# A change to a kernel

A Trainium2 kernel in raw Bass. Each change is traced through the code before it is run; then its result is given, and at the end why.

## The inputs

From the reference program:

~~~python
D_MODEL = 1024
BATCH = 1
SEQ = 512
DEPTH = 1
D_MIX = D_MODEL
D_LRU = D_MIX // 2
LRU_HEADS = 8
LRU_HEAD_DIM = D_LRU // LRU_HEADS
CONV_WIDTH = 4
LRU_C = 8.0
D_FOURIER = D_MIX - D_LRU
FOURIER_GROUPS = 4
FOURIER_GROUP_DIM = D_FOURIER // FOURIER_GROUPS
D_IN_PROJ = 2 * D_LRU + D_FOURIER
N_EXPERTS = 16
CAPACITY_FACTOR = 2
D_FF_EXPERT = 2 * D_MODEL
EPS = 1e-6
CHUNK = 64
LEFT_CHUNKS = 8
BAND_CHUNKS = LEFT_CHUNKS + 1
BAND = BAND_CHUNKS * CHUNK
N_HEADS = 8
HEAD_DIM = 64
ATTN_WIDTH = N_HEADS * HEAD_DIM
MAX_REL = 128
N_REL = CHUNK + MAX_REL
ATTN_SCALE = 1.0 / math.sqrt(HEAD_DIM)
NEG_INF = -1e30
SSM_WIDTH = 512
SSM_GROUP = 16
SSM_GROUPS = SSM_WIDTH // SSM_GROUP
SSM_STATE = 64
DT_MIN = 0.001
DT_MAX = 0.1
NORM_EPS = 1e-6
IN_COLS = 4 * ATTN_WIDTH + 2 * SSM_WIDTH + 2 * D_MODEL
SPLITS = list(np.cumsum([ATTN_WIDTH, ATTN_WIDTH, ATTN_WIDTH, ATTN_WIDTH, SSM_WIDTH, SSM_WIDTH, D_MODEL])[:])
_drawn_inputs = setup_inputs
def setup_inputs(seed=0):
    out = dict(first_inputs(seed))
    for name, value in second_inputs(seed + 1).items():
        if name != "x":
            out[name + "_2"] = value
    return out
def setup_inputs(seed=0):
    import zlib
    import numpy as np
    out = dict(_drawn_inputs(seed))
    spreads = {}
    factors = {'norm1_g': 3.136,
     'conv_b': 2.914,
     'lru_ba_f': 8.0,
     'lru_bx_f': 8.0,
     'lru_ba_b': 8.0,
     'lru_bx_b': 8.0,
     'norm2_g': 3.665,
     'normf_g': 2.712,
     'norm_gain_2': 8.0,
     'rel_bias_2': 8.0,
     'ssm_a_re_2': 64.0,
     'ssm_a_im_2': 64.0,
     'ssm_log_dt_2': 64.0,
     'ssm_b_re_2': 64.0,
     'ssm_b_im_2': 64.0,
     'ssm_c_re_2': 64.0,
     'ssm_c_im_2': 64.0,
     'b_glu_2': 53.947,
     'gate_bias_2': 40.359,
     'final_gain_2': 7.792}
    for name, (base, spread) in spreads.items():
        noise = np.random.default_rng([zlib.crc32(name.encode()), seed]).standard_normal(out[name].shape)
        drawn = base * np.exp(spread * noise) if base else spread * noise
        out[name] = __import__('jax').numpy.asarray(drawn.astype(out[name].dtype))
    for name, factor in factors.items():
        out[name] = (out[name] * factor).astype(out[name].dtype)
    return out
~~~

## The kernel

This version passes the check below. Parts that the changes do not touch are left out, as marked.

~~~python
from contextlib import ExitStack
import numpy as np
import concourse.bass as bass
from concourse import mybir
f32, f32r = mybir.dt.float32, mybir.dt.float32r
ALU = mybir.AluOpType
ACT = mybir.ActivationFunctionType
AX = mybir.AxisListType.X
P = 128
S = 512
D = 1024
TT = S // P
KT = D // P
LRU = D // 2
CT = LRU // P
CONV = 4
CONV_LEFT = CONV // 2
NE = 16
CAP = 2 * S // NE
FF = 2 * D
EPS = 1e-6
# ... lines 22 to 41 left out
UNIT = 2048
RING = 12
RING2 = 3
B1_UNITS = 12
WIDE = 2 * UNIT
E_UNITS = 12
WIDE_RING = RING // 2
EARLY = 3
MOE_RING = WIDE_RING + EARLY
TURN = 3
# ... lines 52 to 55 left out
SLOT8_BACK = 18
MOE_END = B1_UNITS + NE * E_UNITS
# ... lines 58 to 64 stand in the diff
    NCOLS += _w
NCST = 3 * P + CAP + CG
HALF = S // 2
# ... lines 68 to 70 left out
class Jobs:
    def __init__(self, bank_full, unit_used):
        self.bank_full, self.unit_used = bank_full, unit_used
        self.uses, self.told, self.of, self.turn = [0] * 8, [0] * 8, {}, 0
    def add(self, name, bank=None, unit=None):
# ... lines 76 to 87 left out
    def before(self, name):
        return self.of[name][1]
    def end(self, name):
        return self.of[name][2]
def build(nc, x, cols_d, cst_d, wbd_d, w_in, dft_s, w_out, w_gate, w_up, w_down, gf_d, w_in2, relp,
          bc_d, w_glu, w_ao, w_so, w_out2, gfin_d, out, u_dram, y_dram, x_dram, l_dram):
    with ExitStack() as ctx:
        base = (nc.sbuf_base + 31) // 32 * 32
        ends = {}
        def area(name, off, *shape, parts=P, dtype=f32):
            n = int(np.prod(shape))
            assert off >= 0 and off + n <= SBUF, (name, off + n)
            ends[name] = off + -(-n // 8) * 8
            v = nc.alloc_sbuf_tensor_at(name, [P, n], dtype, offset=base + 4 * off)[0:parts, :]
            if len(shape) == 1:
                return v
            letters = "abcd"[:len(shape)]
            return v.rearrange(f"p ({' '.join(letters)}) -> p {' '.join(letters)}",
                               **dict(zip(letters[1:], shape[1:])))
        def area_r(name, off, *shape):
            return area(name, off, *shape, dtype=f32r)
        def flat(v):
            return v.rearrange("p a b -> p (a b)")
# ... lines 111 to 113 left out
        xres = area("xres", RING * UNIT, TT, D)
        nrm = area("nrm", ends["xres"], TT, D)
        hT = area("hT", ends["nrm"], KT, S)
        hT_hi = area_r("hT_hi", ends["nrm"], KT, S)
        hT_lo = area_r("hT_lo", ends["xres"], KT, S)
        added, turned_rows = nrm, xres
        hT_lo2 = area_r("hT_lo2", RING * UNIT, KT, S)
        extra = area("extra", ends["xres"], WIDE)
        cols = area("cols", ends["hT"], NCOLS)
        cst = area("cst", ends["cols"], NCST)
        stat = area("stat", ends["cst"], 64)
# ... lines 125 to 131 stand in the diff
            return cols[:, COL[name] + i:COL[name] + i + n]
        mixT = area("mixT", Z, 2 * CT, S)
# ... lines 134 to 147 left out
        aff = area("aff", Z, TT, NE + 2)
        posT = area("posT", ends["aff"], TT, NE + 2)
        sel = area("sel", ends["posT"], TT, CAP)
        gsel = area("gsel", ends["sel"], TT, 2, CAP)
        gselT = area("gselT", ends["gsel"], TT, P)
        xinT = area("xinT", ends["gselT"], KT, CAP)
        xg = area("xg", ends["xinT"], 512)
        th = area("th", ends["xg"], 2, 512)
        act = area("act", ends["th"], 2, 512)
        actT = area("actT", ends["act"], KT, P)
        eo = area("eo", ends["actT"], 512)
        score = area("score", ends["xg"], S, parts=NE)
        top = area("top", ends["score"], 8, parts=NE)
        taken = area("taken", ends["top"], S, parts=NE)
        rank = area("rank", ends["taken"], S, parts=NE)
# ... lines 163 to 168 stand in the diff
        qT = area("qT", 0 * UNIT, CT, S)
        kT = area("kT", 1 * UNIT, CT, S)
        v_s = area("v_s", 2 * UNIT, TT, LRU)
# ... lines 172 to 205 left out
        gfb = area("gfb", ends[f"early{EARLY - 2}"], D)
# ... lines 207 to 216 left out
        yT = qT
# ... lines 218 to 224 left out
        bank = [ctx.enter_context(nc.psum_tensor(f"bank{b}", [P, 512], f32)) for b in range(8)]
        def sem(name):
            return ctx.enter_context(nc.semaphore(name))
# ... lines 228 to 230 left out
        unit_used = sem("unit_used")
# ... lines 232 to 234 left out
        bank_full = [sem(f"bank_full{b}") for b in range(8)]
        bank_read = [sem(f"bank_read{b}") for b in range(8)]
        x_in = [sem(f"x_in{t}") for t in range(TT)]
        cols_in, cst_in, gf_in, rel_in = sem("cols_in"), sem("cst_in"), sem("gf_in"), sem("rel_in")
        bc_in, gfin_in = sem("bc_in"), sem("gfin_in")
        dve_step, act_step, pool_step = sem("dve_step"), sem("act_step"), sem("pool_step")
        square_sum, root_mean, normed = sem("square_sum"), sem("root_mean"), sem("normed")
# ... lines 242 to 248 left out
        soft_in, aff_ready, pos_ready = (
            sem("soft_in"), sem("aff_ready"), sem("pos_ready"))
        nearly, sel_ready, gsel_ready, tanh_ready, act_ready = (
            sem("nearly"), sem("sel_ready"), sem("gsel_ready"), sem("tanh_ready"), sem("act_ready"))
        u_out, u_in, y_out, y_in = sem("u_out"), sem("u_in"), sem("y_out"), sem("y_in")
        l_out, toep_in = sem("l_out"), sem("toep_in")
        prep_in, prep_exp, prep_sin, sin_arg = (
            sem("prep_in"), sem("prep_exp"), sem("prep_sin"), sem("sin_arg"))
        wext_ready, wc_ready, pw_ready, states_ready = (
            sem("wext_ready"), sem("wc_ready"), sem("pw_ready"), sem("states_ready"))
        bbd_ready, ygelu_in, ytanh, y_ready = (
            sem("bbd_ready"), sem("ygelu_in"), sem("ytanh"), sem("y_ready"))
        max_ready, exp_ready, prob_ready = sem("max_ready"), sem("exp_ready"), sem("prob_ready")
        th_ready, glu_ready, merged = sem("th_ready"), sem("glu_ready"), sem("merged")
# ... lines 263 to 268 stand in the diff
        order_b1 = [("in", 0), ("in", 1), ("in", 2), ("in", 3), ("lru", 0), ("in", 4), ("in", 5), ("lru", 1), ("in", 6),
                    ("in", 7), ("lru", 2), ("in", 8)] + [("four", c) for c in range(2)] + [("mid", 0)] + [
            ("in", 9), ("in", 10), ("lru", 3)] + [("mix", g) for g in range(CT)] + [("in", 11)]
        W_LRU, W_DFT = 5, 6
        jobs.turn = 0
        in_units = (0, 1, 2, 3, 4, 7)
# ... lines 275 to 297 left out
        jobs.uses[0] += 2
        jobs.told[0] += 2
        moe_uses, moe_told = list(jobs.uses), list(jobs.told)
# ... lines 301 to 311 stand in the diff
            jobs.add(f"proj{n}", unit=M + n // 2 if n % 2 else None)
        for u in range(2):
# ... lines 314 to 354 left out
        def full(eng, name):
            eng.wait_ge(*jobs.end(name))
# ... lines 357 to 363 left out
        def place(n):
# ... lines 365 to 368 left out
        def loaded(eng, unit):
# ... lines 370 to 372 left out
            else:
                n = loads_b1[s] + B2_SLOTS[:unit - MOE_END + 1].count(s)
            eng.wait_ge(ring_full[s], 16 * n)
        def view(unit, inner):
# ... lines 377 to 383 stand in the diff
        def hi_of(unit):
            if unit >= M:
# ... lines 386 to 412 left out
        def _(sp):
# ... lines 414 to 463 left out
            with sp.Fori(0, NE // TURN) as i:
                for r in range(TURN):
                    for m in range(E_UNITS):
                        n = (r + 1) * E_UNITS + m
                        sp.wait_ge(unit_used, i * (TURN * E_UNITS) + (B1_UNITS + n - MOE_RING + 1))
# ... lines 469 to 471 left out
            order = [8, 9, 0, 1, 2, 3, 4, 5, 6, 7, 10, 11] + list(range(12, 20))
            for u, c in enumerate(order):
                load(MOE_END + u, w2[:, :, 256 * c:256 * c + 256], 256)
                if u == RING2 - 1:
                    for t in range(TT):
# ... lines 477 to 482 stand in the diff
            for u, (k_w, c) in enumerate(((k_ao, 0), (k_glu, 512), (k_glu, 0), (k_ao, 512), (k_so, 0), (k_so, 512))):
                load(MOE_END + 20 + u, k_w[:, :, c:c + 512], 512)
            for i in range(4):
                load(MOE_END + 26 + i, w_out2.rearrange("(m p) n -> p m n", p=P)[:, 2 * i:2 * i + 2, :], D)
            for o in range(2 * TT):
                t, h = o // 2, slice(o % 2 * 512, o % 2 * 512 + 512)
                sp.wait_ge(final_ready, o + 1)
                sp.dma_start(out[t * P:(t + 1) * P, h], added[:, t, h]).then_inc(stored, 16)
            sp.wait_ge(stored, 16 * 2 * TT)
        @block.tensor
        def _(pe):
            def start(name, **kw):
                b = jobs.bank(name)
                if jobs.before(name):
                    pe.wait_ge(bank_read[b], jobs.before(name))
                return bank[b]
            def finish(name, ins):
                who, _ = jobs.end(name)
                ins.then_inc(who, 1)
            def transposes(prefix, ready0, rows):
                for t in range(TT):
                    pe.wait_ge(normed, ready0 + t + 1)
                    for k in range(KT):
                        b = start(f"{prefix}{k}") if t == 0 else bank[k]
                        last = pe.transpose(b[:, t * P:(t + 1) * P], rows[:, t, k * P:(k + 1) * P], ident)
                        if t == TT - 1:
                            finish(f"{prefix}{k}", last)
# ... lines 510 to 518 left out
            def project(name, w, c0, rows, kn, tiles=None):
                if tiles is None:
                    b = start(name)
                for k in range(kn):
                    if tiles is not None:
                        both_stand(pe, f"{tiles}{k}")
                        if k == 0:
                            b = start(name)
# ... lines 527 to 552 stand in the diff
                    b = start(f"xb{t}_{h}")
                    for q in range(4):
# ... lines 555 to 569 left out
            def out_project(prefix, rows, unit0, ms, rows_ready, router=False):
                for u, m0 in enumerate(ms):
# ... lines 572 to 587 left out
                    if not tail:
                        last.then_inc(unit_used, 1)
            pe.wait_ge(cst_in, 16)
            transposes("xT", 0, nrm)
# ... lines 592 to 598 stand in the diff
                        split(unit)
                    project(f"in{n}", both(unit, 256), (n % 2) * P, (hT_hi, hT_lo), KT)
                elif what == "four":
                    if n == 0:
                        pe.wait_ge(folded, 2)
                    for part in range(2):
                        b = start(f"four{n}_{part}")
                        rows = (fold, mixT[:, CT:2 * CT, 0:HALF])[part]
# ... lines 607 to 667 left out
            b = start("posT")
            for t in range(TT):
# ... lines 670 to 687 stand in the diff
                def arrived(m):
                    if first and m == MOE_RING:
# ... lines 690 to 693 left out
                    pe.wait_ge(moe_full[n % MOE_RING], loads if first else turn * (16 * TURN * E_UNITS // MOE_RING) + loads)
# ... lines 695 to 698 left out
                for m in range(KT):
                    w = arrived(m).rearrange("p (i n) -> p i n", i=2)
                    for i in range(2):
                        k = 2 * (m // 2) + i
                        for q in range(4):
                            o = 64 * (q % 2)
# ... lines 705 to 713 stand in the diff
                    for q in range(4):
                        last = pe.transpose(bank[5 + b][:, q * P:(q + 1) * P], act[:, b, q:4 * P:4], ident)
                    last.then_inc(bank_full[5 + b], 1)
                pe.wait_ge(gsel_ready, e + 1)
                bank_free(1, 1)
# ... lines 719 to 724 stand in the diff
                for j in range(4):
                    w = arrived(KT + j).rearrange("p (i n) -> p i n", i=4)
                    for i in range(4):
                        at = 64 * (j % 2)
                        for n in range(2):
                            last = pe.matmul(bank[7][64 * n:64 * n + 64, :], actT[:, j // 2 * 4 + i, at:at + 64],
# ... lines 731 to 736 stand in the diff
                bank_free(7, 1)
                for o, b in enumerate(SCATTER):
                    t, n = o // 2, o % 2
                    bank_free(b, EU[b] - 1)
                    pe.matmul(bank[b][:, :], gselT[64 * n:64 * n + 64, t, :], eo[64 * n:64 * n + 64, :],
                              start=True, stop=True).then_inc(bank_full[b], 1)
            pe.wait_ge(sel_ready, 1)
            pe.wait_ge(bank_read[0], moe_uses[0] - 2)
            gather()
# ... lines 746 to 757 stand in the diff
                    split(unit)
# ... lines 759 to 868 left out
            for u, (what, n0) in enumerate(last_units):
                tile, rows = operands[what]
# ... lines 871 to 875 left out
        def _(act_e):
            steps = [0]
            def link(ins):
                steps[0] += 1
                ins.then_inc(act_step, 1)
                act_e.wait_ge(act_step, steps[0])
            act_e.dma_start(cst, cst_d).then_inc(cst_in, 16)
            act_e.dma_start(cols, cols_d).then_inc(cols_in, 16)
            def squares(n0, first=None):
                for t in range(TT):
                    if first is not None:
# ... lines 887 to 894 stand in the diff
                full(act_e, name)
                read(name, act_e.activation(dst, bank[jobs.bank(name)][:, :] if src is None else src, ACT.Copy))
            def weights_hi(unit):
                loaded(act_e, unit)
                if unit in (8, 9):
                    act_e.wait_ge(unit_used, unit - 3)
                elif unit == 10:
                    act_e.wait_ge(gt_free, CT)
                elif unit in in_units[2:]:
                    act_e.wait_ge(unit_used, in_units[in_units.index(unit) - 2] + 1)
                elif unit in (M, M + 1):
                    s = B2_HI[unit - M]
                    act_e.wait_ge(unit_used, last_of[s // 2] + 1)
# ... lines 908 to 1007 left out
            for t in range(TT):
                was_read(act_e, f"out{2 * t + 1}")
                act_e.activation(nrm[:, t, :], xres[:, t, :], ACT.Square,
                                 accum_out=stat[:, 8 + t:9 + t]).then_inc(square_sum, 1)
# ... lines 1012 to 1017 left out
            for t in range(TT):
                last = act_e.activation(aff[:, t, 0:NE], bank[jobs.bank("logits")][:, 32 * t:32 * t + NE], ACT.Exp,
                                        scale=stat[:, 12 + t:13 + t], bias=stat[:, 16 + t:17 + t],
                                        accum_out=stat[:, 20 + t:21 + t])
            read("logits", last)
            copy_out("scoreT", score, bank[jobs.bank("scoreT")][0:NE, :])
            full(act_e, "posT")
            read("posT", act_e.activation(posT[:, :, 0:NE], bank[jobs.bank("posT")][:, 0:TT * NE].rearrange("p (t e) -> p t e", t=TT),
# ... lines 1026 to 1062 stand in the diff
            act_e.activation(prep[:, 3, :], prep[:, 1, :], ACT.Exp).then_inc(prep_exp, 1)
            act_e.activation(prep[:, 4, :], prep[:, 1, :], ACT.Exp, scale=float(T8)).then_inc(prep_exp, 1)
            act_e.wait_ge(sin_arg, 1)
            act_e.activation(prep[:, 7, :], prep[:, 5, :], ACT.Sin, scale=0.5).then_inc(prep_sin, 1)
# ... lines 1067 to 1088 left out
            for i in range(STEPS):
                weights_hi(M + 9 + i)
                if i % 2 == 0 and i < HEADS:
                    for a in range(2):
                        for q in range(TT):
                            act_e.wait_ge(max_ready, TT * (i + a) + q + 1)
                            act_e.activation(att_tile(a, q), att_tile(a, q), ACT.Exp, bias=top_of(a, q),
                                             accum_out=sum_of(a, q)).then_inc(exp_ready, 1)
                for n in range(2):
                    name, g = f"gate{2 * i + n}", 2 * i + n
                    full(act_e, name)
# ... lines 1100 to 1105 stand in the diff
                        dst = (gaT if j < KT else gsT)[:, j % KT, :]
                        if j == KT:
# ... lines 1108 to 1161 left out
        def _(pool):
            steps = [0]
            def link(ins):
                steps[0] += 1
                ins.then_inc(pool_step, 1)
                pool.wait_ge(pool_step, steps[0])
# ... lines 1168 to 1185 left out
            pool.wait_ge(unit_used, B1_UNITS + WIDE_RING + EARLY)
            pool.dma_start(gfb, gf_d.partition_broadcast(P)).then_inc(gf_in, 16)
            for t in range(TT):
                c, g = stat[:, 28 + t:29 + t], stat[:, 36 + t:37 + t]
                pool.wait_ge(x_sums, t + 1)
                link(pool.tensor_scalar(c, stat[:, 24 + t:25 + t], 1.0, EPS, ALU.mult, ALU.add))
                link(pool.tensor_scalar(g, c, EPS, 0.0, ALU.mult, ALU.add))
                pool.wait_ge(gained_sums, t + 1)
                link(pool.tensor_tensor(g, g, stat[:, 32 + t:33 + t], ALU.add))
                pool.tensor_tensor(g, g, stat[:, 62:63], ALU.pow).then_inc(root_mean, 1)
# ... lines 1196 to 1205 stand in the diff
            for c in range(CT):
                was_read(pool, f"proj{c}")
# ... lines 1208 to 1267 left out
        def _(dve):
            steps = [0]
            def link(ins):
                steps[0] += 1
                ins.then_inc(dve_step, 1)
                dve.wait_ge(dve_step, steps[0])
            def tt(out_, a, b, op):
                return dve.tensor_tensor(out_, a, b, op)
            def stt(out_, a, s, b, op0, op1):
                return dve.scalar_tensor_tensor(out_, a, s, b, op0, op1)
            def normalise(n0, count0, dst, tiles=range(TT)):
                for t in tiles:
                    dve.wait_ge(root_mean, count0 + t + 1)
                    dve.tensor_scalar(dst[:, t, :], xres[:, t, :], stat[:, n0 + 4 + t:n0 + 5 + t], None,
                                      ALU.mult).then_inc(normed, 1)
            def weights_lo(unit):
                dve.wait_ge(w_hi, split_units.index(unit) + 1)
                tt(used(unit, ring_r[slot_of(unit)]), used(unit, ring[slot_of(unit)]), hi_of(unit),
                   ALU.subtract).then_inc(w_lo, 1)
            def tile_lo(tile, dst, src, hi):
                high_stands(dve, tile)
# ... lines 1289 to 1295 stand in the diff
                                             ALU.subtract))
            dve.wait_ge(cols_in, 16)
            link(dve.tensor_scalar(kneg, col("lam", 0, 2 * CT), -1.0, None, ALU.mult))
            tt(kneg, kneg, col("lam", 0, 2 * CT), ALU.max).then_inc(halves, 1)
# ... lines 1300 to 1424 left out
            name = f"xb{TT - 1}_1"
            full(dve, name)
# ... lines 1427 to 1433 stand in the diff
            full(dve, "logits")
            link(dve.tensor_reduce(stat[:, 16:20], bank[jobs.bank("logits")][:, 0:P].rearrange("p (t e) -> p t e", t=TT)
                                   [:, :, 0:NE], AX, ALU.max, negate=True))
            tt(stat[:, 16:20], stat[:, 16:20], stat[:, 12:16], ALU.mult).then_inc(soft_in, 1)
# ... lines 1438 to 1455 left out
            def select(e):
                return tt(sel, posT[:, :, bass.ds(e, 1)].to_broadcast([P, TT, CAP]),
                          slotrow.unsqueeze(1).to_broadcast([P, TT, CAP]), ALU.is_equal)
            def gated(e):
                return tt(gsel, sel.unsqueeze(2).to_broadcast([P, TT, 2, CAP]),
                          aff[:, :, bass.ds(e, 1)].unsqueeze(3).to_broadcast([P, TT, 2, CAP]), ALU.mult)
            def gathered():
                tt(xinT.rearrange("p (q j) c -> p j q c", j=4),
                   bank[0][:, :].rearrange("p (j q c) -> p j q c", j=4, q=2),
                   col("g2w", 0, KT).rearrange("p (q j) -> p j q", j=4).unsqueeze(3).to_broadcast([P, 4, 2, CAP]),
                   ALU.mult).then_inc(bank_read[0], 1)
            select(0).then_inc(sel_ready, 1)
            dve.wait_ge(sel_ready, 1)
            gated(0).then_inc(gsel_ready, 1)
            dve.wait_ge(bank_full[0], moe_told[0])
# ... lines 1471 to 1488 stand in the diff
                dve.wait_ge(unit_used, e * E_UNITS + (B1_UNITS + KT))
# ... lines 1490 to 1501 stand in the diff
                    cs = slice(o % 2 * 512, o % 2 * 512 + 512)
                    r = added[:, o // 2, cs]
                    filled(b, EF[b] - 1)
                    if first:
                        stt(r, xres[:, o // 2, cs], stat[:, o // 2:o // 2 + 1], bank[b][:, :], ALU.mult,
# ... lines 1507 to 1530 stand in the diff
                tt(s[0], a[0], b[0], ALU.mult)
                tt(s[1], a[1], b[1], ALU.mult)
# ... lines 1533 to 1537 left out
            dve.memset(flat(prep), 0.0).then_inc(prep_in, 1)
# ... lines 1539 to 1809 left out
def lay_out(i):
    f = {k: np.ascontiguousarray(np.asarray(v)) for k, v in i.items()}
    def tiles(v):
# ... lines 1813 to 1821 left out
    parts = {
# ... lines 1823 to 1828 left out
        "log_dt": pairs(np.repeat(f["ssm_log_dt_2"][0][:, None], NS, 1))[:, :, 0],
# ... lines 1830 to 1838 stand in the diff
    ang = 2 * np.pi * (np.outer(n, n) % P) / P
    cst = np.concatenate([np.eye(P), np.cos(ang), np.sin(ang), np.tile(np.arange(1, CAP + 1), (P, 1)),
# ... lines 1841 to 1875 left out
~~~

## The check

Each version is built for the chip and then run in the instruction-level simulator with its race detector on. The run must end, and the outputs must be finite and agree with the reference within bounds. A version can fail by a data race, a semaphore race, a deadlock, NaN or inf, wrong values, a read of memory that it has not written, or a refusal by the build. The simulator fills memory that was never written with NaN and refuses most reads of bytes that still belong to an earlier tile. The race detector takes semaphore waits and drains, with what follows from them, as order. Queue order serves between TensorE's matmuls and transposes, except in the row-tile case below; on another engine it does not order a compute instruction's write after an earlier compute instruction's read, whatever the distance. It also counts as data races, when nothing orders them, two engines on one PSUM bank and 32-partition quadrant, reads included; two matmuls from different row tiles of one tiling mode into one bank and quadrant; and two Pool instructions in which different Q7 cores both read or both write the same 16 partitions, the cores being counted from each operand's start partition. A wait on an engine's compute instruction covers its earlier compute instructions. Most reads of SBUF or PSUM bytes last written under another tensor's name are refused, padding included.

## Change 1, to the kernel above

~~~diff
--- before.py
+++ after.py
@@ -58,7 +58,7 @@
 COLS = [("g1", KT), ("g2", KT), ("gb2", KT), ("conv_w", CONV * CT), ("conv_b", CT),
         ("bias_lru", 4 * CT), ("lam", 2 * CT), ("b_glu", KT), ("gate_b", 2 * KT),
         ("a_re", GP), ("a_im", GP), ("log_dt", GP), ("skip", CT), ("rb_far", HEADS),
-        ("w_router", KT * 2 * NE), ("g2w", KT)]
+        ("w_router", KT * 2 * NE), ("g2w", KT), ("place", TT), ("half", 1)]
 COL, NCOLS = {}, 0
 for _name, _w in COLS:
     COL[_name] = NCOLS
@@ -125,7 +125,8 @@
         hbias = area("hbias", ends["stat"], 4 * CT + 3 * KT)
         kpos = area("kpos", ends["hbias"], 2 * CT)
         kneg = area("kneg", ends["kpos"], 2 * CT)
-        Z = ends["kneg"]
+        slot_row = area("slot_row", ends["kneg"], 1, dtype=mybir.dt.uint32)
+        Z = ends["slot_row"]
         ident, dft, slotrow = cst[:, 0:P], cst[:, P:3 * P], cst[:, 3 * P:3 * P + CAP]
         group_of = cst[:, 3 * P + CAP:NCST]
         def col(name, i=0, n=1):
@@ -163,6 +164,9 @@
         ones = area("ones", ends["rank"], S, parts=NE)
         logT = area("logT", ends["xinT"], P)
         assert ends["ones"] <= ends["eo"]
+        gf_half = area("gf_half", ends["actT"], 512)
+        paired = area("paired", ends["posT"], P)
+        slot_x2 = area("slot_x2", 11 * UNIT, 512)
         early = [area(f"early{EARLY - 1}", ends["nrm"], WIDE)]
         early += [area(f"early{i}", ends["eo"] + i * WIDE, WIDE) for i in range(EARLY - 1)]
         xT = [area("xT_a", ends["mixT"], KT // 2, S), area("xT_b", ends["gt"], KT // 2, S)]
@@ -263,6 +267,11 @@
         between, final_ready, stored = sem("between"), sem("final_ready"), sem("stored")
         x_sums, gained, gained_sums = sem("x_sums"), sem("gained"), sem("gained_sums")
         x_root = sem("x_root")
+        gf_half_in, pairs_ready, slot_sums, slot_gained = (
+            sem("gf_half_in"), sem("pairs_ready"), sem("slot_sums"), sem("slot_gained"))
+        slot_root, slot_normed, slot_x2_ready, slot_x2_out = (
+            sem("slot_root"), sem("slot_normed"), sem("slot_x2_ready"), sem("slot_x2_out"))
+        row_known = sem("row_known")
         jobs = Jobs(bank_full, unit_used)
         for k in range(KT):
             jobs.add(f"xT{k}", k)
@@ -301,11 +310,15 @@
         EU = [3, 3, 2, 1, 1, 2, 2, 2]
         EF = [3, 2, 1, 1, 1, 2, 2, 1]
         SCATTER = (1, 2, 3, 4, 5, 6, 7, 0)
+        LU = [1, 2, 2, 0, 0, 1, 2, 1]
+        LF = [1, 1, 1, 0, 0, 1, 2, 0]
+        LAST = NE - 1
         for b in range(8):
-            jobs.uses[b] += NE * EU[b]
-            jobs.told[b] += NE * EF[b]
+            jobs.uses[b] += LAST * EU[b] + LU[b]
+            jobs.told[b] += LAST * EF[b] + LF[b]
         for k in range(KT):
             jobs.add(f"yT{k}", k)
+        Y_ORDER = (0, 4, 1, 5, 2, 6, 3, 7)
         M = MOE_END
         jobs.turn = 0
         for n in range(12):
@@ -377,7 +390,7 @@
             return ring[slot_of(unit)].rearrange("p (k n) -> p k n", n=inner)
         split_units = [*in_units[:5], W_DFT, in_units[5], *range(8, B1_UNITS), *range(M, M + 30)]
         split_tiles = [f"{n}{k}" for n, w in (("xT", KT), ("four", 2), ("mix", CT), ("lru", CT), ("yT", KT), ("za", CT), ("y", CT),
-                                              ("ys", CT), ("ga", KT)) for k in range(w)]
+                                              ("ys", CT), ("ga", KT)) for k in (Y_ORDER if n == "yT" else range(w))]
         split_tiles = [h for t in split_tiles for h in ([t + "_0", t + "_1"] if t[:4] == "four" else [t])]
         split_tiles.insert(split_tiles.index("mix0"), "mid")
         in_sbuf = [t for t in split_tiles if t not in jobs.of]
@@ -477,6 +490,7 @@
                         sp.wait_ge(between, t + 1)
                         sp.dma_start(x_dram[t * P:(t + 1) * P, :], added[:, t, :]).then_inc(x_saved, 16)
             sp.wait_ge(x_saved, 16 * TT)
+            sp.wait_ge(slot_x2_out, 16)
             sp.wait_ge(*jobs.end(f"pv{PAIRS - 1}"))
             sp.dma_start(added, x_dram.rearrange("(t p) n -> p t n", p=P)).then_inc(x_back, 16)
             k_ao, k_glu, k_so = (w.rearrange("(k p) n -> p k n", p=P) for w in (w_ao, w_glu, w_so))
@@ -527,26 +541,26 @@
                     last = product(b[:, :], [v[:, k, c0:c0 + P] for v in w], [v[:, k, :] for v in rows],
                                    k == 0, k == kn - 1)
                 finish(name, last)
-            def top_first(unit, names, tiles, low):
+            def top_first(unit, names, tiles, low, order):
                 w_top, w_rest = both(unit, 256)
                 pe.wait_ge(w_hi, split_units.index(unit) + 1)
-                for k in range(KT):
+                for k in order:
                     high_stands(pe, f"{tiles}{k}")
                     for n, name in enumerate(names):
-                        if k == 0:
+                        if k == order[0]:
                             start(name)
                         pe.matmul(bank[jobs.bank(name)][:, :], w_top[:, k, n * P:(n + 1) * P], hT_hi[:, k, :],
-                                  start=(k == 0), stop=False)
+                                  start=(k == order[0]), stop=False)
                 split(unit)
                 for n, name in enumerate(names):
                     for k in range(KT):
                         pe.matmul(bank[jobs.bank(name)][:, :], w_rest[:, k, n * P:(n + 1) * P], hT_hi[:, k, :],
                                   start=False, stop=False)
                 for n, name in enumerate(names):
-                    for k in range(KT):
+                    for k in order:
                         both_stand(pe, f"{tiles}{k}")
                         last = pe.matmul(bank[jobs.bank(name)][:, :], w_top[:, k, n * P:(n + 1) * P], low[:, k, :],
-                                         start=False, stop=(k == KT - 1))
+                                         start=False, stop=(k == order[-1]))
                     finish(name, last)
             def turned(t):
                 for h in range(2):
@@ -592,7 +606,7 @@
             for what, n in order_b1:
                 if what == "in" and n < 2:
                     if n == 0:
-                        top_first(in_units[0], ("in0", "in1"), "xT", hT_lo)
+                        top_first(in_units[0], ("in0", "in1"), "xT", hT_lo, range(KT))
                 elif what == "in":
                     unit = in_units[n // 2]
                     if n % 2 == 0:
@@ -670,18 +684,26 @@
                 last = pe.transpose(b[:, t * NE:(t + 1) * NE], rank[:, t * P:(t + 1) * P], ident[0:NE, 0:NE])
             finish("posT", last)
             pe.wait_ge(normed, 2 * TT)
-            def gather():
+            def gather(rows=xres):
                 for t in range(TT):
                     for q in range(2):
                         last = pe.matmul(bank[0][CAP * q:CAP * q + CAP, :], sel[:, t, :],
-                                         xres[:, t, 512 * q:512 * q + 512], start=(t == 0), stop=(t == TT - 1))
+                                         rows[:, t, 512 * q:512 * q + 512], start=(t == 0), stop=(t == TT - 1))
                 last.then_inc(bank_full[0], 1)
+            def other_rows(*ks):
+                for t in range(TT):
+                    pe.wait_ge(normed, 2 * TT + t + 1)
+                for k in ks:
+                    b = start(f"yT{k}")
+                    for t in range(TT):
+                        pe.matmul(b[:, t * P:(t + 1) * P], turned_rows[:, t, k * P:(k + 1) * P], ident,
+                                  is_transpose=True, start=(t == 0), stop=False)
             def gathered_transposes():
                 for j in range(4):
                     last = pe.transpose(bank[0][:, j * P:(j + 1) * P],
                                         xg[:, 2 * P * (j // 2) + j % 2:2 * P * (j // 2 + 1):2], ident)
                 last.then_inc(bank_full[0], 1)
-            def expert(e, turn, r):
+            def expert(e, turn, r, final=False):
                 first = turn is None
                 def bank_free(b, n):
                     pe.wait_ge(bank_read[b], e * EU[b] + (moe_uses[b] + n))
@@ -705,9 +727,15 @@
                             last = pe.matmul(bank[1 + 2 * (m % 2) + q // 2][o:o + 64, :], xinT[:, k, :],
                                              w[:, i, q * 512:(q + 1) * 512], start=(k == 0), stop=(k == KT - 1))
                     last.then_inc(unit_used, 1)
-                pe.wait_ge(sel_ready, e + 2)
-                bank_free(0, 0)
-                gather()
+                    if final and m == 3:
+                        for b in range(8):
+                            if b not in range(1, 5):
+                                bank_free(b, 0)
+                        gather(added)
+                if not final:
+                    pe.wait_ge(sel_ready, e + 2)
+                    bank_free(0, 0)
+                    gather()
                 for b in range(2):
                     pe.wait_ge(act_ready, 2 * e + (b + 1))
                     bank_free(5 + b, 0)
@@ -719,6 +747,12 @@
                 for t in range(TT):
                     last = pe.transpose(bank[1][:, t * P:(t + 1) * P], gsel[:, t, :, :].rearrange("p a b -> p (a b)"), ident)
                 last.then_inc(bank_full[1], 1)
+                if final:
+                    bank_free(2, 1)
+                    for t in range(TT):
+                        last = pe.matmul(bank[2][:, 0:2], gsel[:, t, :, :].rearrange("p a b -> p (a b)"), aff[:, t, LAST:NE + 1],
+                                         start=(t == 0), stop=(t == TT - 1))
+                    last.then_inc(bank_full[2], 1)
                 bank_free(5, 1)
                 bank_free(6, 1)
                 bank_free(7, 0)
@@ -731,6 +765,21 @@
                                              w[:, i, n * 512:n * 512 + 512], start=(j == 0 and i == 0),
                                              stop=(j == 3 and i == 3))
                     last.then_inc(unit_used, 1)
+                    if final and j < 3:
+                        other_rows(*((3, 4), (0, 5), (1, 2))[j])
+                if final:
+                    other_rows(7)
+                    pe.wait_ge(pairs_ready, 1)
+                    pe.wait_ge(slot_sums, 2)
+                    bank_free(6, 1)
+                    pe.matmul(bank[6][:, 0:2], paired, stat[:, 44:46], start=True, stop=True).then_inc(bank_full[6], 1)
+                    other_rows(6)
+                    pe.wait_ge(slot_normed, 1)
+                    for k in Y_ORDER:
+                        n, c = 64 * (k // 4), (k % 4) * P
+                        finish(f"yT{k}", pe.matmul(bank[k][:, :], act[n:n + 64, 0, c:c + P], flat(gselT)[n:n + 64, :],
+                                                   start=False, stop=True))
+                    return
                 bank_free(0, 1)
                 gathered_transposes()
                 bank_free(1, 2)
@@ -746,12 +795,14 @@
             pe.wait_ge(bank_read[0], moe_uses[0] - 1)
             gathered_transposes()
             expert(0, None, 0)
-            with pe.Fori(0, NE // TURN) as i:
+            TURNS = NE // TURN - 1
+            with pe.Fori(0, TURNS) as i:
                 for r in range(TURN):
                     expert(i * TURN + (r + 1), i, r)
-            transposes("yT", 2 * TT, turned_rows)
+            for r in range(TURN):
+                expert(TURNS * TURN + (r + 1), TURNS, r, r == TURN - 1)
             h_both = (hT_hi, hT_lo2)
-            top_first(M, ("proj0", "proj1"), "yT", hT_lo2)
+            top_first(M, ("proj0", "proj1"), "yT", hT_lo2, Y_ORDER)
             for n in range(2, 12):
                 unit = M + n // 2
                 if n % 2 == 0:
@@ -887,8 +938,8 @@
                         first(t)
                     act_e.activation(nrm[:, t, :], xres[:, t, :], ACT.Square,
                                      accum_out=stat[:, n0 + t:n0 + t + 1]).then_inc(square_sum, 1)
-            def scaled_hi(prefix, gain):
-                for k in range(KT):
+            def scaled_hi(prefix, gain, order=range(KT)):
+                for k in order:
                     full(act_e, f"{prefix}{k}")
                     tile_hi(hT_hi[:, k, :], bank[k][:, :], scale=col(gain, k))
             def copy_out(name, dst, src=None):
@@ -1026,37 +1077,50 @@
                                           ACT.Copy))
             act_e.wait_ge(bank_full[0], moe_told[0] - 1)
             act_e.activation(xg, bank[0][:, :], ACT.Copy).then_inc(bank_read[0], 1)
-            with act_e.Fori(0, NE) as e:
+            def expert(e, final=False):
                 def filled(b, n):
                     act_e.wait_ge(bank_full[b], e * EF[b] + (moe_told[b] + n + 1))
+                if final:
+                    for t in range(TT):
+                        b = SCATTER[2 * t + 1]
+                        act_e.wait_ge(bank_read[b], e * EU[b] + moe_uses[b])
+                        if t:
+                            act_e.wait_ge(x_sums, t)
+                        act_e.activation(flat(act), added[:, t, :], ACT.Square, scale=D ** -0.5,
+                                         accum_out=stat[:, 24 + t:25 + t]).then_inc(x_sums, 1)
+                        act_e.wait_ge(gained, t + 1)
+                        if t:
+                            act_e.wait_ge(gained_sums, t)
+                        act_e.activation(flat(actT), turned_rows[:, t, :], ACT.Square, scale=D ** -0.5,
+                                         accum_out=stat[:, 32 + t:33 + t]).then_inc(gained_sums, 1)
+                    filled(0, 0)
+                    act_e.activation(xg, bank[0][:, :], ACT.Copy).then_inc(bank_read[0], 1)
                 act_e.wait_ge(unit_used, e * E_UNITS + (B1_UNITS + KT - 1))
                 for b in range(2):
                     act_e.activation(th[:, b, :], bank[1 + b][:, :], ACT.Tanh, scale=0.5).then_inc(tanh_ready, 1)
-                filled(0, 0)
-                act_e.activation(xg, bank[0][:, :], ACT.Copy).then_inc(bank_read[0], 1)
+                if not final:
+                    filled(0, 0)
+                    act_e.activation(xg, bank[0][:, :], ACT.Copy).then_inc(bank_read[0], 1)
                 for b in range(2):
                     filled(5 + b, 0)
                     act_e.activation(actT[:, 4 * b:4 * b + 4, :].rearrange("p a b -> p (a b)"), bank[5 + b][:, :],
                                      ACT.Copy).then_inc(bank_read[5 + b], 1)
                 filled(1, 0)
                 act_e.activation(flat(gselT), bank[1][:, :], ACT.Copy).then_inc(bank_read[1], 1)
-                act_e.wait_ge(unit_used, e * E_UNITS + (B1_UNITS + E_UNITS))
-                act_e.activation(eo, bank[7][:, :], ACT.Copy).then_inc(bank_read[7], 1)
+                if not final:
+                    act_e.wait_ge(unit_used, e * E_UNITS + (B1_UNITS + E_UNITS))
+                    act_e.activation(eo, bank[7][:, :], ACT.Copy).then_inc(bank_read[7], 1)
+            with act_e.Fori(0, LAST) as e:
+                expert(e)
+            expert(LAST, True)
+            act_e.wait_ge(bank_read[7], jobs.before("yT7"))
+            act_e.activation(flat(xinT), xg, ACT.Square, scale=D ** -0.5, accum_out=stat[:, 44:45]).then_inc(slot_sums, 1)
+            act_e.wait_ge(slot_gained, 1)
+            act_e.activation(th[:, 1, :], th[:, 0, :], ACT.Square, scale=D ** -0.5,
+                             accum_out=stat[:, 45:46]).then_inc(slot_sums, 1)
             weights_hi(M)
+            scaled_hi("yT", "gb2", Y_ORDER)
             weights_hi(M + 1)
-            spare = [flat(hT[:, 2 * i:2 * i + 2, :]) for i in range(4)]
-            for t in range(TT):
-                act_e.wait_ge(bank_read[SCATTER[2 * t + 1]], jobs.before(f"yT{SCATTER[2 * t + 1]}"))
-                if t > 1:
-                    act_e.wait_ge(x_sums, t - 1)
-                act_e.activation(spare[2 * (t % 2)], added[:, t, :], ACT.Square, scale=D ** -0.5,
-                                 accum_out=stat[:, 24 + t:25 + t]).then_inc(x_sums, 1)
-                act_e.wait_ge(gained, t + 1)
-                if t > 1:
-                    act_e.wait_ge(gained_sums, t - 1)
-                act_e.activation(spare[2 * (t % 2) + 1], turned_rows[:, t, :], ACT.Square, scale=D ** -0.5,
-                                 accum_out=stat[:, 32 + t:33 + t]).then_inc(gained_sums, 1)
-            scaled_hi("yT", "gb2")
             act_e.wait_ge(prep_in, 1)
             act_e.activation(prep[:, 0, :], col("log_dt", 0, GP), ACT.Exp).then_inc(prep_exp, 1)
             act_e.wait_ge(prep_in, 2)
@@ -1100,6 +1164,8 @@
                     src = bank[jobs.bank(name)][:, :]
                     if g < 2 * CT:
                         dst = (zaT if g < CT else zsT)[:, g % CT, :]
+                        if g == CT:
+                            act_e.wait_ge(slot_x2_out, 16)
                         act_e.activation(dst, src, ACT.Tanh, scale=0.5).then_inc(th_ready, 1)
                     else:
                         j = g - 2 * CT
@@ -1196,10 +1262,20 @@
             for t in range(TT):
                 c = stat[:, 28 + t:29 + t]
                 pool.tensor_tensor(c, c, stat[:, 62:63], ALU.pow).then_inc(x_root, 1)
-            pool.wait_ge(bank_full[0], moe_told[0] + NE * EF[0])
+            pool.wait_ge(bank_full[0], moe_told[0] + LAST * EF[0])
+            for n in range(2):
+                pool.dma_start(gf_half[64 * n:64 * n + 64, :], gf_d[512 * n:512 * n + 512].partition_broadcast(64)
+                               ).then_inc(gf_half_in, 16)
+            pool.wait_ge(bank_read[6], jobs.before("yT6"))
+            pool.tensor_tensor(stat[:, 50:51], stat[:, 49:50], stat[:, 62:63], ALU.pow).then_inc(slot_root, 1)
+            pool.tensor_tensor(stat[:, 51:52], stat[:, 48:49], stat[:, 62:63], ALU.pow).then_inc(slot_root, 1)
+            full(pool, "yT7")
             pool.dma_start(bc.rearrange("p a g c -> p (a g c)"), bc_d).then_inc(bc_in, 16)
             pool.wait_ge(x_saved, 16 * TT)
-            pool.wait_ge(normed, 3 * TT)
+            pool.wait_ge(row_known, 1)
+            pool.wait_ge(slot_x2_ready, 1)
+            pool.indirect_dma_start(x_dram.rearrange("t (a c) -> (t a) c", a=2),
+                                    bass.IndirectOffsetOnAxis(ap=slot_row, axis=0), slot_x2, None).then_inc(slot_x2_out, 16)
             for h in range(HEADS):
                 pool.dma_start(relb[:, h, :], bass.AP(tensor=relp.tensor, offset=h * (REL + P), ap=[[1, P], [1, REL]])
                                ).then_inc(rel_in, 16)
@@ -1289,7 +1365,7 @@
                 tt(dst, src, hi, ALU.subtract).then_inc(lo_ready, 1)
             def scaled_lo(prefix, gain, ks, low):
                 for k in ks:
-                    if k >= 3 * KT // 4:
+                    if prefix == "xT" and k >= 3 * KT // 4:
                         full(dve, f"{prefix}{KT - 1}")
                     high_stands(dve, f"{prefix}{k}")
                     read(f"{prefix}{k}", stt(low[:, k, :], bank[k][:, :], col(gain, k), hT_hi[:, k, :], ALU.mult,
@@ -1427,7 +1503,7 @@
             read(name, dve.tensor_copy(xT[1][:, :, (TT - 1) * P:TT * P],
                                        bank[jobs.bank(name)][:, :].rearrange("p (k c) -> p k c", c=P)))
             in_place(2)
-            dve.memset(aff[:, :, NE:NE + 2], 0.0)
+            dve.tensor_copy(aff[:, :, NE:NE + 1], col("place", 0, TT).unsqueeze(2))
             dve.memset(posT[:, :, NE:NE + 2], 0.0)
             in_place(3)
             dve.reciprocal(stat[:, 0:4], stat[:, 12:16])
@@ -1471,18 +1547,7 @@
             gathered()
             dve.wait_ge(gsel_ready, 1)
             select(1).then_inc(sel_ready, 1)
-            def gain(t):
-                for b in SCATTER[2 * t:2 * t + 2]:
-                    dve.wait_ge(bank_read[b], jobs.before(f"yT{b}"))
-                tt(turned_rows[:, t, :], added[:, t, :], gfb, ALU.mult).then_inc(gained, 1)
-            def twice_normalised(t):
-                dve.wait_ge(root_mean, 2 * TT + t + 1)
-                r = turned_rows[:, t, :]
-                dve.tensor_scalar(r, r, stat[:, 36 + t:37 + t], None,
-                                  ALU.mult).then_inc(normed, 1)
-            def expert(e, last, first=False):
-                def filled(b, n):
-                    dve.wait_ge(bank_full[b], e * EF[b] + (moe_told[b] + n + 1))
+            def slot_products(e):
                 for b in range(2):
                     dve.wait_ge(tanh_ready, 2 * e + (b + 1))
                     stt(th[:, b, :], th[:, b, :], 1.0, bank[1 + b][:, :], ALU.add, ALU.mult).then_inc(bank_read[1 + b], 1)
@@ -1490,12 +1555,20 @@
                 for b in range(2):
                     dve.wait_ge(bank_read[1 + b], e * EU[1 + b] + (moe_uses[1 + b] + 1))
                     stt(act[:, b, :], th[:, b, :], 0.5, bank[3 + b][:, :], ALU.mult, ALU.mult).then_inc(act_ready, 1)
+            def expert(e, plain=False, first=False):
+                def filled(b, n):
+                    dve.wait_ge(bank_full[b], e * EF[b] + (moe_told[b] + n + 1))
+                slot_products(e)
                 filled(1, 0)
                 dve.wait_ge(sel_ready, e + 2)
-                gated(e + 1).then_inc(gsel_ready, 1)
+                if plain:
+                    dve.tensor_copy(gsel, sel.unsqueeze(2).to_broadcast([P, TT, 2, CAP])).then_inc(gsel_ready, 1)
+                else:
+                    gated(e + 1).then_inc(gsel_ready, 1)
                 filled(0, 0)
-                dve.wait_ge(gsel_ready, e + 2)
-                select(e + 2).then_inc(sel_ready, 1)
+                if not plain:
+                    dve.wait_ge(gsel_ready, e + 2)
+                    select(e + 2).then_inc(sel_ready, 1)
                 filled(0, 1)
                 gathered()
                 for o, b in enumerate(SCATTER):
@@ -1507,24 +1580,52 @@
                             ALU.add).then_inc(bank_read[b], 1)
                     else:
                         tt(r, r, bank[b][:, :], ALU.add).then_inc(bank_read[b], 1)
-                    if last and o % 2:
-                        if o == 1:
-                            dve.wait_ge(gf_in, 16)
-                        gain(o // 2)
-                        if o > 1:
-                            twice_normalised(o // 2 - 1)
             expert(0, False, True)
-            with dve.Fori(1, NE - 1) as e:
-                expert(e, False)
-            expert(NE - 1, True)
-            twice_normalised(TT - 1)
-            scaled_lo("yT", "gb2", range(2), hT_lo2)
-            weights_lo(M)
-            scaled_lo("yT", "gb2", range(2, KT), hT_lo2)
-            weights_lo(M + 1)
+            with dve.Fori(1, LAST - 1) as e:
+                expert(e)
+            expert(LAST - 1, True)
+            def last_full(b, n):
+                dve.wait_ge(bank_full[b], LAST * EF[b] + (moe_told[b] + n + 1))
+            dve.tensor_scalar(stat[:, 40:44], posT[:, :, LAST:NE].rearrange("p a b -> p (a b)"), 0.0, None, ALU.is_equal)
+            dve.wait_ge(gf_in, 16)
+            for t in range(TT):
+                for b in SCATTER[2 * t:2 * t + 2]:
+                    dve.wait_ge(bank_read[b], LAST * EU[b] + moe_uses[b])
+                tt(turned_rows[:, t, :], added[:, t, :], gfb, ALU.mult).then_inc(gained, 1)
+            for t in range(TT):
+                dve.wait_ge(root_mean, 2 * TT + t + 1)
+                r = turned_rows[:, t, :]
+                dve.tensor_scalar(r, r, stat[:, 36 + t:37 + t], stat[:, 40 + t:41 + t], ALU.mult, ALU.mult).then_inc(normed, 1)
+            last_full(0, 0)
             for t in range(TT):
                 dve.wait_ge(x_root, t + 1)
                 stt(added[:, t, :], added[:, t, :], stat[:, 28 + t:29 + t], gfb, ALU.mult, ALU.mult).then_inc(between, 1)
+            dve.wait_ge(gsel_ready, NE)
+            for n in range(2):
+                last = tt(paired[:, 64 * n:64 * n + 64], ident[:, 0:64], ident[:, 64:128], ALU.add)
+            last.then_inc(pairs_ready, 1)
+            slot_products(LAST)
+            last_full(2, 0)
+            dve.tensor_copy(stat[:, 46:48], bank[2][:, 0:2]).then_inc(bank_read[2], 1)
+            dve.wait_ge(bank_read[2], jobs.before("yT2"))
+            tt(slot_row, stat[:, 47:48], col("half"), ALU.add).then_inc(row_known, 1)
+            dve.wait_ge(bank_read[0], jobs.before("yT0"))
+            dve.wait_ge(unit_used, MOE_END)
+            stt(xg, bank[7][:, :], stat[:, 46:47], xg, ALU.mult, ALU.add).then_inc(bank_read[7], 1)
+            dve.wait_ge(gf_half_in, 32)
+            dve.wait_ge(bank_read[7], jobs.before("yT7"))
+            tt(th[:, 0, :], xg, gf_half, ALU.mult).then_inc(slot_gained, 1)
+            last_full(6, 1)
+            link(dve.tensor_scalar(stat[:, 48:49], bank[6][:, 0:1], EPS, None, ALU.add))
+            stt(stat[:, 49:50], stat[:, 48:49], EPS, bank[6][:, 1:2], ALU.mult, ALU.add).then_inc(bank_read[6], 1)
+            dve.wait_ge(slot_root, 1)
+            dve.wait_ge(slot_gained, 1)
+            dve.tensor_scalar(act[:, 0, :], th[:, 0, :], stat[:, 50:51], None, ALU.mult).then_inc(slot_normed, 1)
+            weights_lo(M)
+            scaled_lo("yT", "gb2", Y_ORDER, hT_lo2)
+            dve.wait_ge(slot_root, 2)
+            dve.tensor_scalar(slot_x2, th[:, 0, :], stat[:, 51:52], None, ALU.mult).then_inc(slot_x2_ready, 1)
+            weights_lo(M + 1)
             def p(n):
                 return prep[:, n, :]
             def cmul(dst, a, b, s):
@@ -1830,9 +1931,10 @@
         "skip": tiles(f["ssm_d_2"][0]),
         "rb_far": np.repeat(f["rel_bias_2"][0][:, NREL - 1][None], P, 0),
         "g2w": f["norm2_g"].reshape(KT // 2, P, 2).transpose(1, 0, 2).reshape(P, KT),
+        "place": 2.0 * np.arange(S).reshape(TT, P).T, "half": np.arange(P)[:, None] // CAP + 0.25,
         "w_router": np.pad(f["w_router"].reshape(KT, P, NE).transpose(1, 0, 2), ((0, 0), (0, 0), (0, NE))).reshape(P, -1),
     }
-    cols = np.concatenate([parts[n] for n, _ in COLS], 1)
+    cols = np.concatenate([parts[n] for n, _ in COLS], 1).astype(np.float32)
     c_re, c_im = (f[n][0].transpose(0, 2, 1) for n in ("ssm_c_re_2", "ssm_c_im_2"))
     bc = np.stack([pairs(f["ssm_b_re_2"][0]), pairs(f["ssm_b_im_2"][0]), pairs(c_re), pairs(c_im)], 1)
     n = np.arange(P)
~~~

### Trace

1. Inventory, in diff order.
- COLS gains `place` (4) and `half` (1). A `slot_row` uint32 area goes before Z.
- New areas: `gf_half` on eo's bytes, `paired` on sel's bytes, `slot_x2` at 11*UNIT. Nine semaphores are added.
- LU/LF/LAST recount the banks; `Y_ORDER` enters `split_tiles`. SP waits `slot_x2_out`.
- PE: `top_first` takes an order; `gather(rows)`, `other_rows` and a `final` branch are new; Fori does 4 turns, then three unrolled experts.
- Act: the final expert squares added/turned rows into act/actT, then makes the slot sums.
- Pool: `gf_half` DMA, two pows, an indirect store; the `normed` wait is gone.
- DVE: `slot_products`, a plain gsel, an is_equal mask, slot arithmetic. Host: two columns, and a float32 cast.

2. Do the bank counts agree? Final expert, reads: bank 0 xg copy (1); bank 1 th product and gselT copy (2); bank 2 th product and stat copy (2); banks 3 and 4 none; bank 5 actT (1); bank 6 actT and pair sums (2); bank 7 the slot stt (1). LU = [1,2,2,0,0,1,2,1]. Fulls: 1,1,1,0,0,1,2,0, because bank 7 is signalled through `unit_used`. Both lists match.

3. Loop trips. PE: expert 0; Fori i=0..3 gives 1..12; unrolled 4*3+1..3 gives 13, 14, 15. SP still runs five turns, so it loads experts 1..15. DVE: 0, 1..13, then 14 plain, then inline 15. Act: 0..14, then 15. `MOE_END`=12+192=204 is reached by expert 15's last unit.

4. Selection state. `select(0)` and `select(1)` give sel_ready 2; expert e adds select(e+2), so expert 13 makes select(15) and count 16. Expert 14 on PE waits e+2=16. DVE expert 14 copies sel to gsel, making gsel_ready 16, and does not select again. Thus sel and gsel both hold expert 15. PE expert 15 waits gsel_ready 16. Column NE+1 of aff is now unwritten: the printed reads go up to `aff[:, t, LAST:NE+1]`, columns 15 and 16, and gated reaches only column 14.

5. Is `gather(added)` early? At m==3 PE waits banks 0,5,6,7 at their 15-expert read counts. Bank 0 stands last in SCATTER, and its third read in expert 14 is DVE's final add. Waiting on it covers the earlier DVE adds, so added is complete. Does DVE scale added too early? `last_full(0, 0)` waits for that gather, and x_root follows Act's squares.

6. turned_rows is xres. PE's last xres gather belongs to expert 14, ahead of its bank 0 scatter, and DVE's `bank_read` waits sit behind that. Act reads after `gained`; Pool's root_mean follows gained_sums; the in-place scaling follows root_mean. The mask stat[:,40:44] precedes the `gained` increments, so the same chain covers its read as a scalar. gain's own reads of added are likewise finished before the added rewrite.

7. Scratch writes. Act writes flat(act) and flat(actT) with self waits on x_sums and gained_sums. Old PE reads of both precede expert 14's scatters. DVE's write of act comes after x_root. Act's actT copy waits bank_full[5], which needs act_ready, and DVE reached that only after root_mean. All are ordered by waits.

8. gf_half on eo: Pool waits bank_full[0] at told+45, expert 14's last scatter, so eo has been read. Final never writes eo. paired on sel: DVE is behind last_full(0,0) and gsel_ready 16, so both readers of sel are done. PE reads paired after pairs_ready, with both halves written.

9. PSUM accumulation in yTk. `start=(t == 0)` clears the bank's bits; transposes t=1..3 find clear bits and overwrite their own columns. The Trainium skill (PSUM) states that an fp32 transpose sets its bits, unlike a 2-byte one. The last matmul with start=False therefore adds on all 512 columns. Its K is 64 against the transposes' 128 rows: different tiling modes, and within this accumulation each bank receives only one 64-row tile, so inside it the row-tile rule is not met.

10. Beyond its `normed` waits, other_rows(3,4) needs only old reads, and the product reads of 3 and 4 are behind act_ready. (0,5) needs the xg and actT copies. (1,2) needs the gselT copy and DVE's bank 2 copy, whose full PE issued before the down loop. other_rows(7) needs DVE's stt behind unit_used 204, already issued. Pair sums need slot_sums 2: Act's first sum follows bank_read[7], and the second follows slot_gained, which DVE issues with gf_half loaded. Then DVE reads bank 6, Pool roots, slot_normed arrives. No cycle.

11. Values. gather puts half q at partition 64q+slot. Bank 2 gives the gate in column 0 and 2*token in column 1. `half` adds n+0.25, so rounding and truncation both give 2*token+n, matching the `(t a) c` view. paired sums the partitions equal modulo 64. The root input 49 is EPS*(mean+EPS)+gained mean, the form Pool uses for other rows. Feature tile k uses half k//4 and columns (k%4)*128: right. Nonselected rows have is_equal 1, selected rows 0, so nothing is counted twice.

12. Operands: bank 7 with xg is one PSUM input; bank 6 is one PSUM input. Same-engine dependences: 48 is linked, 47 is read after waiting bank_read[2], th[:,0] after slot_gained. Pool never touches PSUM. posT's `(a b)` merge has b of size one, a plain stride-18 run.

13. hT_lo2 also lies on turned_rows. Does scaled_lo overwrite it early? Every yT finish is issued after other_rows(6), the last reader, so even full(yT0) covers all reads. Act and DVE walk `Y_ORDER`, and split_tiles lists the same order, so the high_stands counts match. top_first starts proj0/proj1 after DVE reads, which depend on no later PE work.

14. Store: the indirect DMA waits x_saved 64, row_known and slot_x2_ready; SP reloads after slot_x2_out 16. Rows are unique. slot_x2's bytes were a MoE ring slot, and DVE is past unit_used 204. Act waits slot_x2_out before g==CT. The placement of bc, prep and later ring slots is left out, so whether bc's DMA behind full yT7 meets DVE's late th read cannot be settled. SBUF growth is small.

15. Weighing: no certain fault was found. The riskiest new access is the hT_lo2 write over turned_rows, closed by the `finish(f"yT{k}", ...)` loop standing after `other_rows(6)`. The residual risk is a race through bc or prep overlapping th or slot_x2. The forecast is a pass.

Verdict before the run: it passes the check (chance of passing: 75 in 100).

### Result

The version passed the check. It also gave the right result on a Trainium2 chip.

## Why change 1 passed

A near version deadlocked:

~~~text
DeadlockException: Deadlock detected!
simulate(): machine quiescent with 47 timeline(s) still parked — deadlock:
  core 0 I-2628: parked on SemWait { wait: SyncWait { sync_type: semaphore, id: 140, ant_name: Some("bank_read3"), wait_mode: sem_ge_imm, wait_value: Some(25), wait_reg: None }, receive_overhead_ns: 29 }
  core 0 I-450: parked on SemWait { wait: SyncWait { sync_type: semaphore, id: 122, ant_name: Some("unit_used"), wait_mode: sem_ge_imm, wait_value: Some(205), wait_reg: None }, receive_overhead_ns: 0 }
  core 0 I-5243: parked on SemWait { wait: SyncWait { sync_type: semaphore, id: 144, ant_name: Some("bank_read7"), wait_mode: sem_ge
~~~

From that version to this one:

~~~diff
--- before.py
+++ after.py
@@ -311,5 +311,5 @@
         EF = [3, 2, 1, 1, 1, 2, 2, 1]
         SCATTER = (1, 2, 3, 4, 5, 6, 7, 0)
-        LU = [1, 2, 2, 1, 1, 1, 2, 1]
+        LU = [1, 2, 2, 0, 0, 1, 2, 1]
         LF = [1, 1, 1, 0, 0, 1, 2, 0]
         LAST = NE - 1
~~~

The easiest place to break is the hand-kept count for banks 3 and 4 in the final expert. `other_rows` starts each bank through `start`, which waits `bank_read[b]` up to `jobs.before(name)`, and that total includes `LU[b]`.

In a normal expert the one counted read of these banks is the scatter add (EU 1). The final expert has no scatter. DVE still reads `bank[3 + b]` in `slot_products`, but that stt increments `act_ready`, not `bank_read`. So `LU = [1, 2, 2, 0, 0, 1, 2, 1]` needs zeros there.

The near version had ones. PE's first call, `other_rows(3, 4)`, then waited for a 16th MoE increment of bank 3 that no instruction makes. The message shows `bank_read3` parked at 25; with 15 + 1 from the MoE that implies 9 earlier uses, and 24 in this version. The parked `unit_used` 205 and `bank_read7` waits likely follow from PE being stuck.

The zeros leave no race. PE passes both `pe.wait_ge(act_ready, 2 * e + (b + 1))` waits before `other_rows(3, 4)`, and `act_ready` rides on the very instructions that read banks 3 and 4. The transposes into those banks therefore come after the reads. The rule, that a wait total must not exceed the increments made, comes from the code; the message confirms it.

The trace in hindsight. The forecast was right. Steps 2 and 10 together decided it: the recount of LU, and "the product reads of 3 and 4 are behind act_ready". Step 2 is false where, under "Final expert, reads", it says "banks 3 and 4 none". Each is read once, by the second stt of `slot_products`; what is zero is its `bank_read` increments. Step 10 supplies the missing fact.

Step 14 rested on left-out lines for the ring slot under `slot_x2` and for the places of `bc` and `prep`. The pass settles the doubt about `bc` or `prep` meeting `th` or `slot_x2` for the simulator's check, and the chip gave the right result.

To carry over. When a loop's last trip is peeled and loses some steps, recount for each PSUM bank the increments that trip really makes. Where a read signals another semaphore, leave it out of the bank's total and find the wait on that other semaphore that orders the bank's next write.
